# A change to a kernel

A Trainium2 kernel in Tile. Each change is traced through the code before it is run; then its result is given, and at the end why.

## The inputs

From the reference program:

~~~python
D_MODEL = 1024
BATCH = 1
SEQ = 256
DEPTH = 2
N_Q_HEADS = 8
N_KV_HEADS = 2
HEAD_DIM = 128
Q_GROUP = N_Q_HEADS // N_KV_HEADS
ATTN_WIDTH = N_Q_HEADS * HEAD_DIM
KV_WIDTH = N_KV_HEADS * HEAD_DIM
ROPE_AXIS_DIM = HEAD_DIM // 2
ROPE_THETA = 10000.0
GRID_W = 64
Q_BLOCK = 128
LRU_WIDTH = D_MODEL
LRU_BLOCKS = 8
LRU_BLOCK_W = LRU_WIDTH // LRU_BLOCKS
CONV_WIDTH = 4
CONV_PAD_LEFT = 2
CONV_PAD_RIGHT = 1
LRU_C = 8.0
N_BRANCHES = 2
IN_WIDTH = ATTN_WIDTH + 2 * KV_WIDTH + 2 * LRU_WIDTH + N_BRANCHES * D_MODEL
D_FF = 2816
N_EXPERTS = 8
TOP_K = 2
EXPERT_FF = 3584
N_DENSE = (DEPTH + 1) // 2
N_MOE = DEPTH // 2
N_MOD = 6
NORM_EPS = 1e-6
kernel_name = "hybrid_rglru_gqa_axialrope_moe_encoder"
~~~

The reference program's inputs, by name, type and shape:

~~~text
x: float32 [1, 256, 1024]
c: float32 [1, 1024]
w_mod: float32 [2, 1024, 6144]
b_mod: float32 [2, 6144]
w_in: float32 [2, 1024, 5632]
q_norm_gain: float32 [2, 128]
k_norm_gain: float32 [2, 128]
conv_w: float32 [2, 4, 1024]
conv_b: float32 [2, 1024]
lru_w_a: float32 [2, 2, 8, 128, 128]
lru_b_a: float32 [2, 2, 1024]
lru_w_x: float32 [2, 2, 8, 128, 128]
lru_b_x: float32 [2, 2, 1024]
lru_lambda: float32 [2, 2, 1024]
w_o_attn: float32 [2, 1024, 1024]
w_o_lru: float32 [2, 1024, 1024]
w_out: float32 [2, 1024, 1024]
ffn_w_gate: float32 [1, 1024, 2816]
ffn_w_up: float32 [1, 1024, 2816]
ffn_w_down: float32 [1, 2816, 1024]
router_w: float32 [1, 1024, 8]
router_b: float32 [1, 8]
moe_w_gate: float32 [1, 8, 1024, 3584]
moe_w_up: float32 [1, 8, 1024, 3584]
moe_w_down: float32 [1, 8, 3584, 1024]
final_gain: float32 [1024]
~~~

## The kernel

This version passes the check below. Parts that the changes do not touch are left out, as marked.

~~~python
import contextlib
import numpy as np
import concourse.bass as bass
import concourse.tile as tile
from concourse import mybir
from concourse.bass import ds
F32 = mybir.dt.float32
F32R = mybir.dt.float32r
I32 = mybir.dt.int32
U32 = mybir.dt.uint32
AF = mybir.ActivationFunctionType
OP = mybir.AluOpType
AX = mybir.AxisListType
T = 256
D = 1024
ND = D // 128
# ... lines 17 to 19 left out
E_FF = 3584
# ... lines 21 to 27 left out
_ID, _IOTA = 0, 128
NC_ = 256
def trunk(tc, a, out, dbg=None):
    nc = tc.nc
    ctx = contextlib.ExitStack()
    cst = ctx.enter_context(tc.tile_pool(name="cst", bufs=1))
    wts = ctx.enter_context(tc.tile_pool(name="wts", bufs=1))
    act = ctx.enter_context(tc.tile_pool(name="act", bufs=1))
    psp = ctx.enter_context(tc.tile_pool(name="psp", bufs=1, space=bass.MemoryType.PSUM))
    ctx.enter_context(tc.manual_schedule())
    V, S, PE, G = nc.vector, nc.scalar, nc.tensor, nc.gpsimd
# ... lines 39 to 50 left out
    def buf(tag, shape, dt=F32, name=None):
        return act.tile(list(shape), dt, name=name or tag, tag=tag, bufs=BUFS.get(tag, 1))
    def big(name, dt=F32, shape=(128, ND, T)):
        return buf("big", shape, dt, name)
    def pm(name, shape):
        return psp.tile(shape, F32, name=name, tag="m", bufs=4)
    def pd(name, shape):
        return psp.tile(shape, F32, name=name, tag="d", bufs=4)
    def axpy(m, r, w):
        V.scalar_tensor_tensor(out=m, in0=r, scalar=w, in1=m, op0=OP.mult, op1=OP.add)
# ... lines 61 to 67 left out
        V.tensor_tensor(out=lo, in0=src, in1=hi.bitcast(F32), op=OP.subtract)
    class Unit:
# ... lines 70 to 73 left out
        def __init__(self, src, mm_hi, mm_lo, post=None):
            self.src, self.mm_hi, self.mm_lo, self.post = src, mm_hi, mm_lo, post
# ... lines 76 to 78 left out
    class Run:
        def __init__(self, units, raw, wl, nxt=(), carry=((), {}, {}), engs=None, extra={}):
            self.units, self.tag, self.wl, self.nxt, self.engs, self.extra = units, raw, wl, nxt, engs or (ON_V,), extra
            self.la = len(SLOTS[wl]) - 1
            self.pe_at, self.ev_at, self.on, self.last_at = {}, {}, {}, {}
            self.raw, self.hi, self.lo = list(carry[0]), dict(carry[1]), dict(carry[2])
            self.i = 0
# ... lines 86 to 90 left out
        def at(self, u, pe=None, ev=None):
            if pe:
                self.pe_at.setdefault(u, []).append(pe)
            if ev:
                self.ev_at.setdefault(u, []).append(ev)
        def defer(self, pe=None, ev=None, d=1):
            self.at(self.i + d, pe, ev)
        def place(self, j):
            return j - sum(x < j for x in self.extra)
        def ahead(self, i):
            n = len(self.raw)
            while n in self.extra or self.place(n) < self.place(i + self.la + 1) + len(SLOTS[self.tag]):
                n += 1
            return n
        def loads(self, upto):
            while len(self.raw) < min(upto, self.total()):
                j, n = len(self.raw), len(self.units)
                src = self.units[j].src if j < n else self.nxt[j - n]
                if j in self.extra:
                    nc.sync.dma_start(out=self.extra[j], in_=src)
                    self.raw.append(self.extra[j])
                else:
                    self.raw.append(load(src, self.tag, halves=self.halves(j)))
        def halves(self, j):
            return j < len(self.units) and self.units[j].halves
        def make_hi(self, j):
            if j < self.total() and j not in self.hi:
                self.hi[j] = slot("wh")
                for c in ((slice(0, 1024), slice(1024, 2048)) if self.halves(j) else (slice(0, 2048),)):
                    S.copy(self.hi[j][:, c], self.raw[j][:, c])
        def make_lo(self, j):
            if j < self.total() and j not in self.lo:
                self.lo[j] = slot(self.wl)
                for eng, c0, c1 in self.on.get(j, HALVES if self.halves(j) else self.engs[j % len(self.engs)]):
                    eng.tensor_tensor(out=self.lo[j][:, c0:c1], in0=self.raw[j][:, c0:c1],
                                      in1=self.hi[j][:, c0:c1].bitcast(F32), op=OP.subtract)
# ... lines 127 to 132 left out
        def go(self, upto=None):
            upto = len(self.units) if upto is None else upto
            while self.i < upto:
# ... lines 136 to 149 left out
                for f in self.pe_at.pop(i, []):
# ... lines 151 to 154 left out
                for f in self.ev_at.pop(i, []) + self.last_at.pop(i, []):
# ... lines 156 to 161 left out
    xT = act.tile([128, ND, T], F32, name="xT", tag="xT", bufs=1)
    con = cst.tile([128, NC_], F32, name="con")
    ones = cst.tile([128, 128], F32, name="ones")
    V.memset(ones, 1.0)
    eps = cst.tile([128, 1], F32, name="eps")
    V.memset(eps, EPS)
    ident = con[:, _ID:_ID + 128]
    iota = con[:, _IOTA:_IOTA + 128]
    crow = act.tile([128, D], F32, name="crow", tag="row", bufs=1)
    modc = [cst.tile([128, 48], F32, name=f"modc{l}") for l in range(2)]
    class Mod:
        def __init__(self, l, i):
            self.l, self.i = l, i
            self.c = modc[l][:, 4 * i:4 * i + 4]
            self.r = [None, None]
        def load1(self, hv, q=None, tag="mod", halves=False):
            self.r[hv] = load(a["w_mod"][self.l, self.i, hv], tag, q, halves)
        def cols(self, j):
            return self.r[j // 2][:, (j % 2) * D:(j % 2 + 1) * D], self.c[:, j:j + 1]
        def sum(self, j):
            r, c = self.cols(j)
            V.scalar_tensor_tensor(out=r, in0=r, scalar=1.0, in1=crow, op0=OP.mult, op1=OP.mult, accum_out=c)
        def mul(self, j):
            r, c = self.cols(j)
            G.tensor_tensor(out=r, in0=r, in1=crow, op=OP.mult)
        def add(self, j):
            r, c = self.cols(j)
# ... lines 189 to 196 left out
    def mod_task(run, u0, m, n, tag="mod"):
        run.at(u0 - 1, ev=lambda: m.load1(0, G, tag))
        if tag != "mod1":
            run.at(u0 - 1, ev=lambda: m.load1(1, G, tag))
# ... lines 201 to 203 left out
        if tag == "mod1":
            run.at(u0 + 2, ev=lambda: m.load1(1, G, tag))
# ... lines 206 to 210 left out
    def rsqrt(y, x, scale, eng=V, tag="rq"):
        n = x.shape[1]
        m = buf(tag + "m", [128, 8])[:, 0:n]
        u = buf(tag + "u", [128, 8])[:, 0:n]
        V.tensor_scalar(m, x, scale, EPS, op0=OP.mult, op1=OP.add)
        yi = y.bitcast(I32)
        V.tensor_scalar(yi, m.bitcast(I32), 1, None, op0=OP.logical_shift_right)
        V.tensor_scalar(yi, yi, -1.0, float(0x5f3759df), op0=OP.mult, op1=OP.add)
        for _ in range(3):
# ... lines 220 to 227 left out
    class Norm:
        def __init__(self, bank=pd, rw=None):
            self.p, self.bank, self.rw, self.begun = None, bank, rw, False
        def square(self, f):
            sq = buf("t1k", [128, T], name="sq")
            S.activation(sq, xT[:, f, :], AF.Square)
            return sq
        def pair(self, f):
            sq = buf("t2k", [128, 2, T], name="sq2")
            S.activation(sq, xT[:, f:f + 2, :], AF.Square)
            return sq
        def mm(self, o, lhsT, rhs, last):
            if self.p is None:
                self.p = self.bank("ssq", [128, 9, 2])
            PE.matmul(o(self.p), lhsT, rhs, start=not self.begun, stop=last, skip_group_check=True)
            self.begun = True
        def sums(self, sq, last=False):
            for t in range(2):
                self.mm(lambda p: p[:, 8, t:t + 1], sq[:, t * 128:(t + 1) * 128], ones[:, 0:1], last)
# ... lines 247 to 262 left out
        def scale(self, bank):
            self.root()
            dg = buf("t1k", [128, 2, 128], name="dg")
            V.tensor_tensor(out=dg, in0=ident[:, None, :].to_broadcast([128, 2, 128]),
                            in1=self.rs[:, :, None].to_broadcast([128, 2, 128]), op=OP.mult)
            self.rb = bank("rb", [128, T])
            PE.matmul(self.rb, ones, dg.rearrange("p t n -> p (t n)"), start=True, stop=True)
        def split(self, l, sh, sc):
            self.hh, self.hl = big("hh", F32R), big("hl", F32R)
            self.part(l, sh, sc, range(ND), 9)()
            return self.hh, self.hl
        def part(self, l, sh, sc, fs, late=4, room=None):
            prev = []
            def low():
                f, h = prev.pop(0)
# ... lines 278 to 282 left out
            for f in fs:
                if room is None and f % 2 == 0:
                    two = buf("t2k", [128, 2, T], name="h")
                h = room[:, f, :] if room is not None else two[:, f % 2, :]
# ... lines 287 to 293 left out
    def unit_T(src, x, use, last=False, new=False):
        st = {}
        kw = dict(skip_group_check=True)
        def part(fs, w, parts, first):
            w = w.rearrange("p (k f) -> p k f", k=ND)
            for k in range(ND):
                for f in fs:
                    for v, xv in enumerate(parts):
                        PE.matmul(st["p"][f][:, 0, :], w[:, k, f * 128:(f + 1) * 128], xv[:, k, :],
                                  start=(f == fs[0] and k == 0 and v == 0 and first), stop=(not first and k == ND - 1), **kw)
        def mm_hi(w):
            st["w"] = w
            if last:
                st["p"] = [pm("gt", [128, 1, T]), pm("gt", [128, 1, T])]
            else:
                p = pm("gt", [128, 2, T])
# ... lines 310 to 328 left out
    def units_tok(src, x, use):
        st = {}
        def half(hv):
            def go(w, parts, first, last):
                for kk in range(4):
                    for t in range(2):
                        for v, xv in enumerate(parts):
                            PE.matmul(st["p"][t], xv[:, 4 * hv + kk, t * 128:(t + 1) * 128], w[:, kk * 512:(kk + 1) * 512],
                                      start=(first and kk == 0 and v == 0), stop=(last and kk == 3))
            def mm_hi(w):
                if hv == 0:
                    st["p"] = [pm("gk", [128, 512]) for _ in range(2)]
# ... lines 341 to 346 left out
    def mixer(l, nrm, run, U):
# ... lines 348 to 350 left out
        units = run.units
        def h():
            return M["hh"], M["hl"]
        def tiny():
            lam = vec[:, vb + _LAM:vb + _LAM + 16]
            sp = buf("rt", [128, 6, 16], name="sp")
# ... lines 357 to 375 left out
        def tables():
            cs = buf("t2k", [128, 2, 256], name="cs")
            gn = buf("t1k", [128, 2, 128], name="gn")
# ... lines 379 to 382 left out
            for g in range(2):
                for t in range(2):
                    ts = slice(t * 128, (t + 1) * 128)
# ... lines 386 to 391 left out
        def use_xr(b):
            def use(p):
                if b == 0:
                    M["xc"] = buf("big2", [128, ND, T], name="xc")
                xr = buf("t1k", [128, T], name="xr")
                S.copy(xr, p[:, 1, :])
# ... lines 398 to 407 left out
        def lru(hf, u_load, u_gate, u_root, u_scan):
# ... lines 409 to 412 left out
            def gate_pe(e, j):
                def go():
                    p = K["p", e, j] = pd("gate", [128, 2, T])
                    for g in range(2):
                        PE.matmul(p[:, g, :], K["w"][:, g, e, j, :], M["xc"][:, n0 + j, :], start=True, stop=True)
                return go
            def gate_ev(e, j):
                def go():
                    if j == 0:
                        tri = big("tri", F32, (128, 2, 4, T))
# ... lines 423 to 431 left out
                    if j == 3:
                        xc = M["xc"][:, n0:n0 + 4, :]
                        G.tensor_tensor(out=ti, in0=ti, in1=xc, op=OP.mult)
                        G.tensor_tensor(out=ti, in0=ti, in1=xc, op=OP.add)
# ... lines 436 to 441 left out
            def scan(e):
                def go():
                    tr, ti, la = K[e]
                    if hf == 0 and e == 0:
                        M["hs"] = big("hs")
# ... lines 447 to 454 left out
                    else:
                        V.tensor_tensor_scan(out=tr.rearrange("p n t -> p (n t)")[:, ::-1], data0=af[:, ::-1],
                                             data1=uf[:, ::-1], initial=0.0, op0=OP.mult, op1=OP.add)
                        G.tensor_tensor(out=hs, in0=hs, in1=tr, op=OP.add)
# ... lines 459 to 469 left out
        def rope(p, n, g, t, ss):
            sq = buf("t2k", [128, n, 128], name="qsq")
            o = buf("t2k", [128, n, 128], name="qr")
            u = buf("t2k", [128, n, 128], name="qu")
            ts = slice(t * 128, (t + 1) * 128)
# ... lines 475 to 480 left out
            V.tensor_tensor(out=o, in0=p3, in1=tab[:, g, 0, ts][:, None, :].to_broadcast([128, n, 128]), op=OP.mult)
            for s in range(2):
                V.tensor_tensor(out=u5[:, :, :, s, :], in0=p5[:, :, :, 1 - s, :],
                                in1=s4[:, :, s, :][:, None, :, :].to_broadcast([128, n, 2, 32]), op=OP.mult)
            G.tensor_tensor(out=o, in0=o, in1=u, op=OP.add)
            V.tensor_reduce(out=ss, in_=sq, axis=AX.X, op=OP.add)
            return o
        def use_kv(p):
# ... lines 489 to 493 left out
            for t in range(2):
                os.append(rope(p[t][:, 0:256], 2, 1, t, sm[:, 2 * t:2 * t + 2]))
                S.copy(M["vt"][:, t, :], p[t][:, 256:512])
            rk = buf("rsk", [128, 4])
            rsqrt(rk, sm, 1.0 / 128, G, "rp")
            for t in range(2):
                G.tensor_tensor(out=os[t], in0=os[t], in1=rk[:, 2 * t:2 * t + 2][:, :, None].to_broadcast([128, 2, 128]), op=OP.mult)
            def pe():
                M["kp"] = pd("kTp", [128, 2, T])
                for t in range(2):
                    for g in range(2):
                        PE.transpose(M["kp"][:, g, t * 128:(t + 1) * 128], os[t][:, g, :], ident)
            run.defer(pe, lambda: S.copy(M["kT"], M["kp"]), d=2)
        def use_q(c):
            def use(p):
                if c == 0:
                    M["qT"] = big("qT")
                sq = buf("smq", [128, 2, 4])
                def one(t):
                    o = rope(p[t], 4, 0, t, sq[:, t, :])
                    P = {}
                    def pe():
                        P["p"] = pd("qTp", [128, 4, 128])
                        for j in range(4):
                            PE.transpose(P["p"][:, j, :], o[:, j, :], ident)
                    def ev():
                        S.copy(M["qT"][:, 4 * c:4 * c + 4, t * 128:(t + 1) * 128], P["p"])
                        if t == 1:
                            r = M["rq", c] = buf("rsq", [128, 8])
                            rsqrt(r, sq.rearrange("p t h -> p (t h)"), 1.0 / 128, G, "rp")
                            G.tensor_scalar(r, r, 128.0 ** -0.5, None, op0=OP.mult)
                    run.defer(pe, ev, d=2)
                one(0)
                run.defer(ev=lambda: one(1))
            return use
        def heads(h0, u):
# ... lines 530 to 532 left out
            def scores():
                for n in hs:
                    H["s", n] = pd("score", [128, 2, T])
                    for t in range(2):
                        PE.matmul(H["s", n][:, t, :], M["qT"][:, h0 + n, t * 128:(t + 1) * 128], M["kT"][:, g, :],
                                  start=True, stop=True)
            def softmax():
                sc = buf("sc", [128, 3, 2, 2])
                rq = M["rq", c].rearrange("p (t h) -> p t h", t=2)[:, :, h0 % 4:h0 % 4 + 2]
                for n in hs:
                    V.tensor_reduce(out=sc[:, 0, :, n], in_=H["s", n], axis=AX.X, op=OP.max)
                V.scalar_tensor_tensor(out=sc[:, 1], in0=sc[:, 0], scalar=-1.0, in1=rq, op0=OP.mult, op1=OP.mult)
                for n in hs:
                    pr = H["p", n] = buf("t2k", [128, 2, T], name="pr")
# ... lines 547 to 553 left out
                G.tensor_tensor(out=p, in0=p, in1=sc[:, 2, :, 1:2].to_broadcast([128, 2, T]), op=OP.mult)
            def turn_pe():
                for n in hs:
                    H["t", n] = pm("prT", [128, 2, T])
                    for t in range(2):
                        for k in range(2):
                            PE.transpose(H["t", n][:, k, t * 128:(t + 1) * 128],
                                         H["p", n][:, t, k * 128:(k + 1) * 128], ident)
            def turn_ev():
                for n in hs:
                    H["pT", n] = buf("t2k", [128, 2, T], name="pT")
                    S.copy(H["pT", n], H["t", n])
            def values_pe():
                H["y"] = pd("yat", [128, 2, T])
                for n in hs:
                    for k in range(2):
                        PE.matmul(H["y"][:, n, :], M["vt"][:, k, g * 128:(g + 1) * 128], H["pT", n][:, k, :],
                                  start=(k == 0), stop=(k == 1))
            def values_ev():
                if h0 == 0:
                    M["ah"], M["al"] = big("ah", F32R), buf("big2", [128, ND, T], F32R, "al")
# ... lines 575 to 578 left out
        def use_gate(n, b):
            def use(p):
                if b == 0:
                    M[n] = big(n)
                S.activation(M[n][:, 2 * b:2 * b + 2, :], p, AF.Tanh, scale=0.5)
            return use
        def use_xg(b):
            def use(p):
                if b == 0:
                    M["yh"], M["yl"] = big("yh", F32R), big("yl", F32R)
                fs = slice(2 * b, 2 * b + 2)
                ge = buf("t2k", [128, 2, T], name="ge")
# ... lines 591 to 599 left out
        def use_oattn(b):
            def use(p):
                if b == 0:
                    M["mh"], M["ml"] = big("mh", F32R), big("ml", F32R)
                fs = slice(2 * b, 2 * b + 2)
# ... lines 605 to 609 left out
        n2 = Norm(rw=(lambda: R["rw"]) if l else None)
        def use_out(b):
            sq = [None, None]
            def one(p, j):
                f = 2 * b + j
                V.scalar_tensor_tensor(out=xT[:, f, :], in0=p, scalar=modcol(l, 2, f),
                                       in1=xT[:, f, :], op0=OP.mult, op1=OP.add)
            def pe():
                if b == 3:
                    n2.sums(M["sq"][:, 0, :])
                for j in range(2):
                    n2.route(2 * b + j)
                    if b == 3:
                        n2.sums(sq[j], j == 1)
            def use(p):
                one(p[:, 0, :], 0)
                one(p[:, 1, :], 1)
# ... lines 627 to 629 left out
                else:
                    G.tensor_tensor(out=M["sq"], in0=M["sq"], in1=s2, op=OP.add)
                if b == 2:
                    G.tensor_tensor(out=M["sq"][:, 0, :], in0=M["sq"][:, 0, :], in1=M["sq"][:, 1, :], op=OP.add)
                run.defer(pe, d=0)
            def use_last(p, j):
                one(p[:, 0, :], j)
# ... lines 637 to 652 left out
        def pre():
            if l:
                nrm.scale(pd)
                nrm.split(1, 0, 1)
            M["hh"], M["hl"] = nrm.hh, nrm.hl
        units[U].pre = pre
# ... lines 659 to 677 left out
    def ffn(nrm, run, U):
        M = {}
        NB = D_FF // 256
        units = run.units
        n1 = Norm(pm)
# ... lines 683 to 688 left out
        def use_up(b):
            def use(p):
                sg = buf("t2k", [128, 2, T], name="sg")
                Ah, Al = (buf("t2k", [128, 2, T], F32R, "A" + v) for v in "hl")
# ... lines 693 to 695 left out
                M["A", b] = Ah, Al
            return use
        def unit_down(b):
            st = {}
            last = b == NB - 1
            def go(v, w, i, dt):
                PE.matmul(M["dac"][dt // 2][:, dt % 2, :], w[:, i * D + dt * 128:i * D + (dt + 1) * 128],
                          M["A", b][v][:, i, :], start=(v == 0 and not st.get("lo") and b == 0 and i == 0 and dt % 2 == 0),
                          stop=(last and i == 1 and bool(st.get("lo"))), skip_group_check=True)
            def mm_hi(w):
                if b == 0:
                    M["dac"] = [pd("dacc", [128, 2, T]) for _ in range(4)]
# ... lines 708 to 752 left out
        def pre():
            nrm.scale(pd)
            M["hh"], M["hl"] = nrm.split(0, 3, 4)
        units[U].pre = pre
# ... lines 757 to 759 left out
    NF = E_FF // 512
    PAIR = 12 * NF
    BLOCKS = NE // 2 * PAIR
    def steps_of(names):
        return [(t[0], t[1], int(t[2:]), b) for t in names for b in range(2 if t[1] == "i" else 1)]
    TOGETHER = ["Ai0", "Bi0"]
    for s_ in range(1, NF):
        TOGETHER += [f"Ai{s_}", f"Ad{s_ - 1}", f"Bi{s_}", f"Bd{s_ - 1}"]
    TOGETHER[-1:] = [f"Ad{NF - 1}", f"Bd{NF - 2}", f"Bd{NF - 1}"]
    TOGETHER = steps_of(TOGETHER)
    ALONE = ["Ai0"]
    for s_ in range(1, NF):
# ... lines 772 to 777 stand in the diff
    def in_order(g):
        X, *u = TOGETHER[g % PAIR // 2]
        return block(2 * (g // PAIR) + (X == "B"), *u, g % 2)
    def ring(g):
        return R["ring"][g % R["size"]]
    def fetch_moe(upto):
        while R["n"] < min(upto, BLOCKS):
            nc.sync.dma_start(out=ring(R["n"]), in_=in_order(R["n"]))
            R["n"] += 1
    def router_dve():
        rw = vec[:, _VR:_VR + 64].rearrange("p (k e) -> p k e", k=ND)
        t = buf("t1k", [128, 8, 8], name="rwt")
        c = buf("rwc", [128, 8])
        V.tensor_tensor(out=t.rearrange("p e k -> p k e"), in0=rw,
                        in1=modc[1][:, 24:32][:, :, None].to_broadcast([128, 8, 8]), op=OP.mult)
        V.tensor_reduce(out=c, in_=t, axis=AX.X, op=OP.add)
        V.tensor_tensor(out=rw, in0=rw, in1=modc[1][:, 32:40][:, :, None].to_broadcast([128, 8, 8]), op=OP.mult)
        R["rw"] = rw
        R["c"] = c
    def router_pe():
        R["p"] = pd("rbias", [128, 8])
        PE.matmul(R["p"], ones, R["c"], start=True, stop=True)
    def router_ev():
        R["b"] = buf("rb", [128, 8])
        V.tensor_tensor(out=R["b"], in0=R["p"], in1=rbrow, op=OP.add)
    def begin0():
        tri = buf("t1k", [128, 128], name="tri")
        nc.sync.dma_start(out=tri, in_=a["tri"])
# ... lines 806 to 811 stand in the diff
    def begin():
        R["ring"] += raws[:3] + [place3(F32)]
        fetch_moe(7)
    def begin2():
        R["acc"] = big("acc", F32, (128, 2, D))
        R["rows"] = {(t, 0): to_rows(t, 0) for t in range(2)}
        for t in range(2):
            V.tensor_copy(R["acc"][:, t, 0:512], R["rows"][t, 0])
    def to_rows(t, q):
        p = pm("rows", [128, 4, 128])
        for j in range(4):
            PE.transpose(p[:, j, :], xT[:, 4 * q + j, t * 128:(t + 1) * 128], ident)
        return p.rearrange("p a b -> p (a b)")
    def moe(nrm):
        tri, all1 = R["tri"][:, 0:128], R["tri"][:, 128:256]
        acc, th = R["acc"], big("th", F32, (128, 2, D))
        for t in range(2):
            R["rows"][t, 1] = to_rows(t, 1)
        for n in ("wh0", "wh1", "wh2", "wl0", "wl1"):
            R["ring"].append(wts.tile([128, 2048], F32, name=n + "r", tag=n, bufs=1))
        R["ring"] += [big("ring", F32, (128, 2048)) for _ in range(2)]
        R["ring"].append(buf("big2", [128, 2048], F32, "ring2"))
        assert len(R["ring"]) == R["size"]
        fetch_moe(R["size"])
        nrm.root()
        for q in range(2):
            for t in range(2):
                S.activation(th[:, t, q * 512:(q + 1) * 512], R["rows"][t, q], AF.Identity, scale=nrm.rs[:, t:t + 1])
        for t in range(2):
            S.copy(acc[:, t, 512:], R["rows"][t, 1])
        lg = buf("lg", [128, 2, 8])
        rt = buf("rt", [128, 2, 8, 8])
        mx, sel, cw, pos, m1, pos2 = (rt[:, :, j, :] for j in range(6))
# ... lines 845 to 847 left out
        def f1(t):
            V.scalar_tensor_tensor(out=lg[:, t, :], in0=nrm.p[:, 0:8, t], scalar=nrm.rs[:, t:t + 1], in1=R["b"],
# ... lines 850 to 856 left out
        def f5(t):
            V.tensor_scalar(sel[:, t, :], iota[:, 0:8], fx[:, t, 0:1], None, op0=OP.is_equal)
            V.tensor_scalar(m1[:, t, :], iota[:, 0:8], fx[:, t, 1:2], None, op0=OP.is_equal)
        tmr = R["tri"][:, 256:272].rearrange("p (t e) -> p t e", t=2)
# ... lines 861 to 865 left out
        pp = pd("posp", [128, 3, 8])
        PE.matmul(pp[:, 0, :], tri, tmr[:, 0, :], start=True, stop=True)
        PE.matmul(pp[:, 1, :], all1, tmr[:, 0, :], start=True, stop=False)
        PE.matmul(pp[:, 1, :], tri, tmr[:, 1, :], start=False, stop=True)
        PE.matmul(pp[:, 2, :], all1, tmr[:, 0, :], start=True, stop=False)
        PE.matmul(pp[:, 2, :], all1, tmr[:, 1, :], start=False, stop=True)
        V.tensor_tensor(out=pw[:, :, 1:2], in0=mx[:, :, 1:2], in1=mx[:, :, 0:1], op=OP.subtract)
        S.activation(pw[:, :, 1:2], pw[:, :, 1:2], AF.Exp)
        S.activation(buf("sqt", [128, 1]), eps, AF.Silu)
        ci = buf("ci", [128, 8], I32)
        V.scalar_tensor_tensor(out=pos, in0=pp[:, 0:2, :], scalar=1.0, in1=tmr.bitcast(F32), op0=OP.add, op1=OP.mult)
        V.tensor_scalar(pos, pos, -1.0, None, op0=OP.add)
# ... lines 878 to 884 stand in the diff
                V.tensor_scalar(oh[:, t, :], iota, (pos2 if second else pos)[:, t, e:e + 1], None, op0=OP.is_equal)
            return oh
        def gather(oh, x, q):
            p = pm("gat", [128, 4, 128])
            for j in range(4):
                k = 4 * q + j
                for t in range(2):
                    PE.matmul(p[:, j, :], th[:, t, k * 128:(k + 1) * 128], oh[:, t, :], start=(t == 0), stop=(t == 1))
            def ev():
                for j in range(4):
# ... lines 895 to 903 left out
        class Flow:
            def __init__(self):
                self.units, self.pe_at, self.ev_at, self.i = [], {}, {}, 0
            def at(self, u, pe=None, ev=None):
                if pe:
                    self.pe_at.setdefault(u, []).append(pe)
                if ev:
                    self.ev_at.setdefault(u, []).append(ev)
            def defer(self, pe=None, ev=None, d=1):
                self.at(self.i + d, pe, ev)
            def gather(self, u, e, x, second=False):
                st = {}
                self.at(u, ev=lambda: st.update(o=pick(e, second)))
                for q in range(2):
                    self.at(u + 1 + q, lambda q=q: st.update({q: gather(st["o"], x, q)}), lambda q=q: st[q]())
            def go(self, raw):
                for i, u in enumerate(self.units):
                    self.i = i
                    u(raw(i))
                    for f in self.pe_at.pop(i, []) + self.ev_at.pop(i, []):
# ... lines 924 to 966 stand in the diff
                else:
                    self.flow.defer(pe, ev)
# ... lines 969 to 989 stand in the diff
                        for t in range(2):
                            PE.transpose(p[:, t, :], ow[:, t].rearrange("p r s -> p (r s)"), ident)
                        S.copy(Sw[:, place + g], p)
# ... lines 993 to 1008 stand in the diff
                    cc = slice(c * 512, (c + 1) * 512)
                    V.tensor_tensor(out=acc[:, t, cc], in0=acc[:, t, cc], in1=p[c], op=OP.add)
                    if self.e == NE - 1:
                        finish(t, c)
            def end(self):
                self.rows()
                p = [self.scatter(t, pm) for t in range(2)]
                for t in range(2):
                    self.add(t, p[t])
        fs = buf("fs", [128, 2, 2])
        fgrow = th[:, 0, :]
        def finish(t, c):
            cc = slice(c * 512, (c + 1) * 512)
            S.activation(buf("t2k", [128, 512], name="fsq"), acc[:, t, cc], AF.Square, accum_out=fs[:, t, c:c + 1])
            if c == 0:
                G.tensor_tensor(out=acc[:, t, cc], in0=acc[:, t, cc], in1=fgrow[:, cc], op=OP.mult)
        def gate_row(flow):
            dg = {}
            def diag(q):
                dg[q] = [buf("t1k", [128, 2, 128], name="dg") for _ in range(2)]
                for j in range(4):
                    V.tensor_scalar(dg[q][j // 2][:, j % 2, :], ident, modcol(1, 5, 4 * q + j), None, op0=OP.mult)
# ... lines 1031 to 1051 stand in the diff
            if p + 1 < NE // 2:
                f.gather(12, 2 * p + 2, x_of(2 * p + 2))
                f.gather(18, 2 * p + 3, x_of(2 * p + 3))
            else:
                f.at(4, ev=lambda: nc.sync.dma_start(out=fgrow, in_=a["final_gain"][None, :].partition_broadcast(128)))
# ... lines 1057 to 1063 stand in the diff
                f.at(last + 1 + t, lambda t=t: st.update({t: A.scatter(t, pm)}), lambda t=t: A.add(t, st[t]))
            base, size = PAIR * p, R["size"]
            def raw(i):
                fetch_moe(base + 2 * i + size)
                return [ring(base + 2 * i + h) for h in range(2)]
            f.go(raw)
            fetch_moe(base + PAIR + size)
# ... lines 1071 to 1077 stand in the diff
                for q in range(2):
                    gather(o, xbig[:, e % 2], q)()
            f.at(ALONE.index(("A", "d", NF - 3, 0)), X.backs(0))
            st = {"n": 0}
            def raw(i):
                while st["n"] < min(2 * i + R["size"], 2 * len(ALONE)):
                    nc.sync.dma_start(out=ring(base + st["n"]), in_=block(e, *ALONE[st["n"] // 2][1:], st["n"] % 2))
                    st["n"] += 1
                return [ring(base + 2 * i + h) for h in range(2)]
            f.go(raw)
            X.end()
        def general(p, groups):
            base = PAIR * p
            if p == 0:
                f = Flow()
                f.units = [lambda raw: None] * 9
                f.gather(0, 1, x_of(1))
                gate_row(f)
                f.go(lambda i: None)
            if p + 1 < NE // 2:
                for e in (2 * p + 2, 2 * p + 3):
                    o = pick(e)
                    for q in range(2):
                        gather(o, x_of(e), q)()
            else:
                nc.sync.dma_start(out=fgrow, in_=a["final_gain"][None, :].partition_broadcast(128))
# ... lines 1104 to 1133 stand in the diff
        V.tensor_scalar(pw[:, :, 0:1], pw[:, :, 1:2], 1.0, None, op0=OP.add)
        V.reciprocal(pw[:, :, 0:1], pw[:, :, 0:1])
        V.tensor_tensor(out=pw[:, :, 1:2], in0=pw[:, :, 1:2], in1=pw[:, :, 0:1], op=OP.mult)
        for t in range(2):
            V.tensor_scalar(cw[:, t, :], sel[:, t, :], pw[:, t, 0:1], None, op0=OP.mult)
            V.scalar_tensor_tensor(out=cw[:, t, :], in0=m1[:, t, :], scalar=pw[:, t, 1:2], in1=cw[:, t, :],
                                   op0=OP.mult, op1=OP.add)
        for p in range(NE // 2):
            n0 = R["n"]
# ... lines 1143 to 1159 stand in the diff
        fr.root(ss)
        for t in range(2):
            to = out[0, t * 128:(t + 1) * 128, :]
            S.activation(acc[:, t, 0:512], acc[:, t, 0:512], AF.Identity, scale=fr.rs[:, t:t + 1])
            nc.sync.dma_start(out=to[:, 0:512], in_=acc[:, t, 0:512])
            V.scalar_tensor_tensor(out=acc[:, t, 512:], in0=acc[:, t, 512:], scalar=fr.rs[:, t:t + 1], in1=fgrow[:, 512:],
                                   op0=OP.mult, op1=OP.mult)
            nc.sync.dma_start(out=to[:, 512:], in_=acc[:, t, 512:])
    nc.sync.dma_start(out=crow, in_=a["c"].partition_broadcast(128))
    start = [Mod(0, i) for i in range(4)]
# ... lines 1170 to 1174 left out
    n1 = Norm(pm)
# ... lines 1176 to 1179 left out
    for n, (u, k, tag) in enumerate(MODS):
        mod_task(run, u, Mod(0, 4 + n), k, tag)
    for n, (l, i) in enumerate([(0, 10), (0, 11), (1, 0), (1, 1), (1, 2), (1, 3), (1, 4), (1, 5)]):
        mod_task(run, MIX + 1 + 4 * n - (n == 7), Mod(l, i), 3)
    for n, (u, k, tag) in enumerate(MODS):
        mod_task(run, MIX + FFN + u, Mod(1, 6 + n), k, tag)
    n1.hh, n1.hl = big("hh", F32R), big("hl", F32R)
    c0, c1, c2, c3 = (start[i] for i in (0, 2, 1, 3))
# ... lines 1188 to 1195 left out
    for j in range(4):
        c0.sum(j)
# ... lines 1198 to 1200 left out
    run.units[0].halves = True
    run.loads(1)
    c0.done()
    c1.done()
    sq = big("sq")
    S.activation(sq, xT, AF.Square)
    G.tensor_tensor(out=sq[:, 0:4, :], in0=sq[:, 0:4, :], in1=sq[:, 4:8, :], op=OP.add)
# ... lines 1208 to 1213 left out
    n1.scale(pm)
# ... lines 1215 to 1223 left out
    run.on[0] = [(G, 0, 1024), (G, 1024, 2048)]
# ... lines 1225 to 1245 left out
def _by_cols(w):
    b = w.shape[:-2]
    w = w.reshape(b + (ND, 128, w.shape[-1] // 256, 256))
    return np.ascontiguousarray(np.moveaxis(w, -2, -4).swapaxes(-3, -2)).reshape(b + (-1, 128, 2048))
def _by_depth(w):
    b = w.shape[:-2]
    w = w.reshape(b + (2, 4, 128, w.shape[-1] // 512, 512))
    return np.ascontiguousarray(np.moveaxis(w, -2, -5).swapaxes(-3, -2)).reshape(b + (-1, 2, 128, 2048))
def _by_depth_n(w):
    b = w.shape[:-2]
    w = w.reshape(b + (-1, 4, 128, 2, 512))
    return np.ascontiguousarray(np.moveaxis(w, -2, -4).swapaxes(-3, -2)).reshape(b + (-1, 2, 128, 2048))
def _by_rows(w):
    b = w.shape[:-2]
    w = w.reshape(b + (w.shape[-2] // 256, 2, 128, D))
# ... lines 1261 to 1264 left out
def _layout(inputs):
# ... lines 1266 to 1285 left out
    arrays["vecs"] = np.concatenate(parts, axis=1)
# ... lines 1287 to 1292 left out
    pos = np.arange(T)
    inv = np.exp(np.float32(-np.log(10000.0)) * (np.float32(2.0) * np.arange(32, dtype=np.float32) / np.float32(64))).astype(np.float32)
    ang = np.stack([(pos // GRID_W).astype(np.float32)[:, None] * inv, (pos % GRID_W).astype(np.float32)[:, None] * inv], 1)
    cos = np.cos(ang.astype(np.float64))[:, :, None, :] * np.ones((1, 1, 2, 1))
# ... lines 1297 to 1301 left out
def kernel(**inputs):
# ... lines 1303 to 1306 left out
    aps = {n: nc.dram_tensor(f"in_{n}_dram", v.shape, mybir.dt.from_np(v.dtype), kind="ExternalInput").ap()
# ... lines 1308 to 1313 left out
~~~

## The check

Each version is built for the chip and then run in the instruction-level simulator with its race detector on. The run must end, and the outputs must be finite and agree with the reference within bounds. A version can fail by a data race, a semaphore race, a deadlock, NaN or inf, wrong values, a read of memory that it has not written, or a refusal by the build. The simulator fills memory that was never written with NaN and refuses most reads of bytes that still belong to an earlier tile. Tile gives a tile its slot at its first write; tiles of one tag take their slots in the order in which the code first writes them, while other ready work may be reordered; a deadlock over slots is found when the kernel is built. The race detector takes semaphore waits and drains, with what follows from them, as order. Queue order serves between TensorE's matmuls and transposes, except in the row-tile case below; on another engine it does not order a compute instruction's write after an earlier compute instruction's read, whatever the distance. It also counts as data races, when nothing orders them, two engines on one PSUM bank and 32-partition quadrant, reads included; two matmuls from different row tiles of one tiling mode into one bank and quadrant; and two Pool instructions in which different Q7 cores both read or both write the same 16 partitions, the cores being counted from each operand's start partition. A wait on an engine's compute instruction covers its earlier compute instructions. Most reads of SBUF or PSUM bytes last written under another tensor's name are refused, padding included.

## Change 1, to the kernel above

~~~diff
--- before.py
+++ after.py
@@ -772,6 +772,8 @@
         ALONE += [f"Ai{s_}", f"Ad{s_ - 1}"]
     ALONE = steps_of(ALONE + [f"Ad{NF - 1}"])
     assert 2 * len(TOGETHER) == PAIR and 4 * len(ALONE) == PAIR
+    WAYS = [(2, 2), (3, 2), (4, 2), (5, 1), (6, 2)]
+    NW = len(WAYS)
     R = {"ring": [], "n": 0}
     def block(e, kind, s, b, i):
         return a[("moe_w_gate", "moe_w_up")[i]][e, 2 * s + b] if kind == "i" else a["moe_w_down"][e, s, i]
@@ -806,6 +808,12 @@
         R["tri"] = buf("t2k", [128, 272], F32R, name="trir")
         G.tensor_copy(R["tri"][:, 0:128], tri)
         G.tensor_copy(R["tri"][:, 128:256], ones)
+        wy = R["ways"] = buf("wy", [128, 3, NW + 1])
+        for i, (qa, qb) in enumerate(WAYS):
+            for j, v in enumerate((32.0 * qa, 32.0 * qb, float(i))):
+                G.memset(wy[:, j, i:i + 1], v)
+        for j, v in enumerate((512.0, 512.0, float(NW))):
+            G.memset(wy[:, j, NW:], v)
         R["ring"] += raws[4:]
         R["size"] = 15
         fetch_moe(3)
@@ -878,7 +886,8 @@
         xs = [big("xs", F32, (128, 2, ND, 128)) for _ in range(2)]
         xbig = act.tile([128, 2, ND, 128], F32, name="xbig", tag="xT", bufs=1)
         Sw = big("Sw", F32, (128, 4, 2, 128))
-        g2h = act.tile([128, 512], F32, name="g2h", tag="row", bufs=1)
+        g2 = act.tile([128, 768], F32, name="g2h", tag="row", bufs=1)
+        g2h, g2q = g2[:, 0:512], g2[:, 512:768]
         def pick(e, second=False):
             oh = buf("t1k", [128, 2, 128], name="oh")
             for t in range(2):
@@ -924,43 +933,55 @@
                         f()
                 assert not self.pe_at and not self.ev_at
         class Expert:
-            def __init__(self, e, n, flow):
-                self.e, self.n, self.flow = e, n, flow
+            def __init__(self, e, q, flow):
+                self.e, self.flow = e, flow
+                self.size = [64] * (q // 2) + [32] * (q % 2)
+                self.n = len(self.size)
                 self.E, self.A, self.Y = {}, {}, None
             def x(self, g, k):
                 x = x_of(self.e) if g < 2 else xbig[:, self.e % 2]
-                return x[:, k, g % 2 * 64:g % 2 * 64 + 64]
+                return x[:, k, g % 2 * 64:g % 2 * 64 + self.size[g]]
+            def cols(self, g):
+                return 8 * self.size[g]
+            def places(self, g):
+                z, n = self.size[g], self.cols(g)
+                return [(slice(z * i, z * i + z), i * n // 512, slice(i * n % 512, i * n % 512 + n)) for i in range(128 // z)]
             def unit(self, kind, s, b):
                 return (lambda raw: self.unit_in(s, b, raw)) if kind == "i" else lambda raw: self.unit_down(s, b, raw)
             def unit_in(self, s, b, raw):
                 w = [r.rearrange("p (k f) -> p k f", k=4) for r in raw]
                 if b == 0:
-                    self.E[s] = [pm("egu", [128, 512]) for _ in range(self.n)]
+                    self.E[s] = [pm("egu", [128, self.cols(g)]) for g in range(self.n)]
                 for kk in range(4):
                     k = 4 * b + kk
                     for g in range(self.n):
-                        for m in range(2):
-                            PE.matmul(self.E[s][g][64 * m:64 * m + 64, :], self.x(g, k), w[m][:, kk, :],
+                        for h, m, cc in self.places(g):
+                            PE.matmul(self.E[s][g][h, :], self.x(g, k), w[m][:, kk, cc],
                                       start=(k == 0), stop=(k == ND - 1))
                 if b == 1:
                     self.flow.defer(ev=lambda: self.silu(s), d=0)
             def silu(self, s):
                 As, pt = [], []
-                for E in self.E.pop(s):
-                    A = buf("t2k", [64, 512], name="A")
+                for g, E in enumerate(self.E.pop(s)):
+                    A = buf("t2k", [64, self.cols(g)], name="A")
                     S.activation(A, E[0:64, :], AF.Silu)
                     V.tensor_tensor(out=A, in0=A, in1=E[64:128, :], op=OP.mult)
                     As.append(A)
                 at = self.A[s] = buf("t4k", [128, self.n, 4, 64], name="AT")
                 def pe():
                     for A in As:
-                        p = pm("aT", [128, 4, 64])
-                        for j in range(4):
+                        nj = A.shape[1] // 128
+                        p = pm("aT", [128, nj, 64])
+                        for j in range(nj):
                             PE.transpose(p[:, j, :], A[:, j * 128:(j + 1) * 128], ident[0:64, 0:64])
                         pt.append(p)
                 def ev():
                     for g, p in enumerate(pt):
-                        S.copy(at[:, g], p)
+                        if self.size[g] == 64:
+                            S.copy(at[:, g], p)
+                        else:
+                            S.copy(at[:, g, :, 0:32].rearrange("p (h j) s -> p j h s", h=2),
+                                   p.rearrange("p j (h s) -> p j h s", h=2))
                 if self.n > 3:
                     pe()
                     ev()
@@ -969,21 +990,22 @@
             def unit_down(self, s, b, raw):
                 w = [r.rearrange("p (j n) -> p j n", j=4) for r in raw]
                 if s == 0:
-                    self.Y = [pd("Y", [128, 512]) for _ in range(self.n)]
+                    self.Y = [pd("Y", [128, self.cols(g)]) for g in range(self.n)]
                 for j in range(4):
                     for g in range(self.n):
-                        for c in range(2):
-                            PE.matmul(self.Y[g][64 * c:64 * c + 64, :], self.A[s][:, g, j, :], w[c][:, j, :],
+                        for h, c, cc in self.places(g):
+                            PE.matmul(self.Y[g][h, :], self.A[s][:, g, j, 0:self.size[g]], w[c][:, j, cc],
                                       start=(s == 0 and j == 0), stop=(s == NF - 1 and j == 3))
             def backs(self, place):
                 self.place = place
                 pt = []
                 def pe():
                     for g in range(self.n):
-                        ow = buf("t1k", [128, 2, 2, 64], name="ow")
+                        z = self.size[g]
+                        ow = buf("t1k", [128, 2, 128 // z, z], name="ow")
                         c0, e = g % 2 * 64, self.e
                         for t in range(2):
-                            V.tensor_scalar(ow[:, t], iota[:, c0:c0 + 64][:, None, :].to_broadcast([128, 2, 64]),
+                            V.tensor_scalar(ow[:, t], iota[:, c0:c0 + z][:, None, :].to_broadcast([128, 128 // z, z]),
                                             (pos2 if g > 1 else pos)[:, t, e:e + 1], cw[:, t, e:e + 1],
                                             op0=OP.is_equal, op1=OP.mult)
                         p = pm("owT", [128, 2, 128])
@@ -993,16 +1015,16 @@
                 return pe
             def rows(self):
                 self.ys = []
-                for Y in self.Y:
-                    ys = buf("t2k", [128, 512], name="ys")
-                    V.tensor_tensor(out=ys, in0=Y, in1=g2h, op=OP.mult)
+                for g, Y in enumerate(self.Y):
+                    ys = buf("t2k", [128, self.cols(g)], name="ys")
+                    V.tensor_tensor(out=ys, in0=Y, in1=g2h if self.size[g] == 64 else g2q, op=OP.mult)
                     self.ys.append(ys)
             def scatter(self, t, bank):
                 p = [bank("sct", [128, 512]) for _ in range(2)]
                 for g, ys in enumerate(self.ys):
-                    for c in range(2):
-                        h = slice(64 * c, 64 * c + 64)
-                        PE.matmul(p[c], Sw[h, self.place + g, t, :], ys[h, :], start=(g == 0), stop=(g == self.n - 1))
+                    for h, c, cc in self.places(g):
+                        PE.matmul(p[c][:, cc], Sw[h, self.place + g, t, :], ys[h, :], start=(g == 0),
+                                  stop=(g == self.n - 1))
                 return p
             def add(self, t, p):
                 for c in range(2):
@@ -1031,21 +1053,26 @@
             def pe(q):
                 if q == 0:
                     dg["p"] = pm("g2", [128, 4, 128])
+                    dg["q"] = pm("g2", [128, 2, 128])
                 for j in range(4):
                     PE.matmul(dg["p"][64 * q:64 * q + 64, j, :], ones[:, 0:64], dg[q][j // 2][:, j % 2, :],
                               start=True, stop=True)
+                for j in range(4):
+                    c = 32 * (2 * q + j // 2)
+                    PE.matmul(dg["q"][c:c + 32, j % 2, :], ones[:, 0:32], dg[q][j // 2][:, j % 2, :], start=True, stop=True)
             for q in range(2):
-                flow.at(4 + 3 * q, ev=lambda q=q: diag(q))
-                flow.at(5 + 3 * q, lambda q=q: pe(q))
-            flow.at(8, ev=lambda: S.copy(g2h, dg["p"].rearrange("p a b -> p (a b)")))
-        def together(p, n):
+                flow.at(4, ev=lambda q=q: diag(q))
+                flow.at(5, lambda q=q: pe(q))
+            flow.at(5, ev=lambda: S.copy(g2h, dg["p"].rearrange("p a b -> p (a b)")))
+            flow.at(5, ev=lambda: S.copy(g2q, dg["q"].rearrange("p a b -> p (a b)")))
+        def together(p, qa, qb):
             f = Flow()
-            X = {"A": Expert(2 * p, n, f), "B": Expert(2 * p + 1, 1, f)}
+            X = {"A": Expert(2 * p, qa, f), "B": Expert(2 * p + 1, qb, f)}
             f.units = [X[x].unit(kind, s, b) for x, kind, s, b in TOGETHER]
             if p == 0:
                 f.gather(0, 1, x_of(1))
                 gate_row(f)
-            if n > 2:
+            if qa > 4:
                 o = pick(2 * p, True)
                 for q in range(2):
                     gather(o, xbig[:, 0], q)()
@@ -1057,7 +1084,7 @@
                 f.at(PAIR // 2 - 2, ev=lambda: S.activation(buf("sqt", [128, 1]), eps, AF.Sqrt))
             last = max(i for i, u in enumerate(TOGETHER) if u[0] == "A")
             f.at(TOGETHER.index(("A", "d", NF - 3, 0)), X["A"].backs(0))
-            f.at(TOGETHER.index(("B", "d", NF - 3, 0)), X["B"].backs(n))
+            f.at(TOGETHER.index(("B", "d", NF - 3, 0)), X["B"].backs(X["A"].n))
             A, st = X["A"], {}
             f.at(last, ev=A.rows)
             for t in range(2):
@@ -1071,7 +1098,7 @@
             X["B"].end()
         def alone(e, n, base):
             f = Flow()
-            X = Expert(e, n, f)
+            X = Expert(e, 2 * n, f)
             f.units = [X.unit(kind, s, b) for _, kind, s, b in ALONE]
             if n > 2:
                 o = pick(e, True)
@@ -1104,30 +1131,33 @@
                 S.activation(buf("sqt", [128, 1]), eps, AF.Sqrt)
             for i in range(2):
                 e = 2 * p + i
-                with tc.If(groups[i] > (13 if i == 0 else 1)) as many:
+                with tc.If(groups[i] > (NW + 1 if i == 0 else 1)) as many:
                     alone(e, 4, base + 42 * i)
                 with many.Else():
-                    with tc.If(groups[i] > (12 if i == 0 else 0)) as two:
+                    with tc.If(groups[i] > (NW if i == 0 else 0)) as two:
                         alone(e, 2, base + 42 * i)
                     with two.Else():
                         alone(e, 1, base + 42 * i)
             R["n"] = base + PAIR
             fetch_moe(base + PAIR + R["size"])
-        gr = rt[:, 0, 6:8, 0:4]
         pc = pp[:, 2, :].rearrange("p (e two) -> p two e", two=2)
+        gr = rt[:, 0, 6, :].rearrange("p (two e) -> p two e", two=2)
+        wn = buf("wn", [128, 2, 4, NW + 1])
         for i in range(2):
-            V.tensor_scalar(gr[:, i, :], pc[:, i, :], 64.0, None, op0=OP.is_gt)
-            for c in (128.0, 192.0):
-                V.scalar_tensor_tensor(out=gr[:, i, :], in0=pc[:, i, :], scalar=c, in1=gr[:, i, :], op0=OP.is_gt, op1=OP.add)
-        way = rt[:, 1, 6, 0:4]
-        V.scalar_tensor_tensor(out=way, in0=gr[:, 1, :], scalar=3.0, in1=gr[:, 0, :], op0=OP.mult, op1=OP.add)
-        V.tensor_scalar(way, way, 3.0, 4.0, op0=OP.min, op1=OP.mult)
+            V.tensor_tensor(out=wn[:, i], in0=pc[:, i, :][:, :, None].to_broadcast([128, 4, NW + 1]),
+                            in1=R["ways"][:, i, :][:, None, :].to_broadcast([128, 4, NW + 1]), op=OP.is_gt)
+        V.tensor_tensor(out=wn[:, 0], in0=wn[:, 0], in1=wn[:, 1], op=OP.max)
+        V.scalar_tensor_tensor(out=wn[:, 0], in0=wn[:, 0], scalar=100.0,
+                               in1=R["ways"][:, 2, :][:, None, :].to_broadcast([128, 4, NW + 1]), op0=OP.mult, op1=OP.add)
+        V.tensor_scalar(gr, pc, 64.0, None, op0=OP.is_gt)
+        V.scalar_tensor_tensor(out=gr, in0=pc, scalar=128.0, in1=gr, op0=OP.is_gt, op1=OP.add)
+        V.tensor_tensor(out=wn[:, 0, :, NW], in0=wn[:, 0, :, NW], in1=gr[:, 0, :], op=OP.add)
         cv = ci.rearrange("p (e two) -> p two e", two=2)
-        V.tensor_tensor(out=cv[:, 0, :], in0=way, in1=gr[:, 0, :], op=OP.add)
+        V.tensor_reduce(out=cv[:, 0, :], in_=wn[:, 0], axis=AX.X, op=OP.min)
         V.tensor_copy(cv[:, 1, :], gr[:, 1, :])
         oh0 = pick(0)
         evs = [gather(oh0, x_of(0), q) for q in range(2)]
-        cnt = nc.values_load_multi_w_load_instructions(ci[0:1, :], min_val=0, max_val=16)[1]
+        cnt = nc.values_load_multi_w_load_instructions(ci[0:1, :], min_val=0, max_val=NW + 2)[1]
         for f in evs:
             f()
         V.tensor_scalar(pos2, pos, -128.0, None, op0=OP.add)
@@ -1143,17 +1173,19 @@
             def branch(f, *args):
                 R["n"] = n0
                 f(p, *args)
-            way_p = cnt[2 * p]
-            with tc.If(way_p > 3) as more:
-                with tc.If(way_p > 7) as yet:
-                    with tc.If(way_p > 11) as other:
+            def choose(w0, w1):
+                if w1 - w0 == 1:
+                    if w0 == NW:
                         branch(general, cnt[2 * p:2 * p + 2])
-                    with other.Else():
-                        branch(together, 3)
-                with yet.Else():
-                    branch(together, 2)
-            with more.Else():
-                branch(together, 1)
+                    else:
+                        branch(together, *WAYS[w0])
+                    return
+                mid = (w0 + w1) // 2
+                with tc.If(cnt[2 * p] > mid - 1) as more:
+                    choose(mid, w1)
+                with more.Else():
+                    choose(w0, mid)
+            choose(0, NW + 1)
         fr = Norm()
         ss = buf("rs", [128, 2])
         V.tensor_tensor(out=ss, in0=fs[:, :, 0], in1=fs[:, :, 1], op=OP.add)
~~~

### Trace

1. Hunks in order.
- `WAYS` and `NW` = 5 are added.
- `begin0` writes a [128,3,6] tile `wy` with Pool memsets.
- The "row" tile becomes 768 wide, split into `g2h` and `g2q`.
- `Expert` takes `q` quarters. `size` lists groups of 64, with one of 32 when q is odd. `cols` is 512 or 256, and `places` lists 2 or 4 partition slices.
- `unit_in`, `silu`, `unit_down`, `backs`, `rows` and `scatter` follow `places` (tags m, d, t1k, t2k, t4k).
- `gate_row` makes a second m bank and moves both diagonals to unit 4 and both matmul sets to unit 5.
- `together` takes `qa, qb`; `alone` passes `2 * n`; `general` uses new thresholds.
- The way is now computed through `wn`, and a binary tree of `If` blocks picks it.

2. `wy`: columns 0 to 4 are memset for each j, and `wy[:, j, NW:]` fills column 5. All 18 columns are written before `R["ways"]` is read. Rows are 64,96,128,160,192,512; 64,64,64,32,64,512; and 0 to 5. Initialisation is complete.

3. Way selection. Is a wrong way possible? `wn[:,0]` is 1 where A's count exceeds 32qa, and the max with `wn[:,1]` adds B's test. Times 100 plus the index, the minimum is the first fitting way. Counts never reach 512, so entry 5 always offers 5. `gr[:,0]` adds 0, 1 or 2 to it, giving 5 to 7. The load limit is `NW + 2` = 7. In `general`, `> 6` gives many, `> 5` gives two, otherwise one. Here `pc` is the only PSUM tensor input of each instruction. Values agree.

4. Tree: `choose(0,6)` splits at 3 with `cnt > 2`, then (0,3) at 1, (1,3) at 2, (3,6) at 4 and (4,6) at 5. Each leaf is one way and leaf 5 is `general`. Every value 0 to 7 reaches its leaf.

5. `places` for size 32: n = 256, giving (0:32, c 0, 0:256), (32:64, c 0, 256:512), (64:96, c 1, 0:256), (96:128, c 1, 256:512). For size 64 it gives (0:64, 0, 0:512) and (64:128, 1, 0:512), the old layout.

6. `unit_in` with size 32: the output is `E[g][32i:32i+32, :]`, 256 columns, and the stationary operand `self.x(g,k)` is [128,32]. The contraction spans all 128 rows, so there is one row tile and four column tiles. Each writes its own quadrant, so one `start=True` does not clear another. The Trainium skill (PSUM page) makes the zero region bank × quadrants written. Nothing clashes here.

7. `silu`: partitions 0:32 hold gate features 0:256, 32:64 hold 256:512, and 64:128 hold the up half. After transposing, `p[f,j,32h+s]` is feature 256h+128j+f. The view `(h j) s -> p j h s` puts it at index 2h+j. The unwritten columns 32:64 of `at` are never read, because `unit_down` uses `0:self.size[g]`. No NaN from there.

8. `unit_down`: `Y` partition block i holds output columns 256i to 256i+255, again with 128-row contraction. `g2q` block 2q+j//2 holds gate columns 128(4q+j) at half j%2, which is the same mapping. Every byte of `g2` is written by the two copies before `rows`. Values match.

9. `gate_row` banks: could five m tiles be live? Unit 4 is Ai1 b0, so with `qa` 5 or 6 it holds three "egu" tiles. At unit 5, `pe(0)` takes `dg["p"]` and then `dg["q"]`, the fifth of four slots. The `ev_at[5]` list has the two gate copies first, then `silu(1)`. If ScalarE kept code order, `S.copy(g2h...)` would wait for `pe(1)`, queued behind the blocked write, with the releasing Silu behind that copy. But Silu needs only E, already written, and other ready work may be reordered ahead. So a deadlock is possible but not established. The t1k count needed for four `dg` tiles is in omitted lines.

10. `backs`: `ow` is [128,2,4,32] for size 32, 256 elements as before. The transpose puts slot s at partitions 32i+s for each t, matching the four row blocks of `ys`. The operands of `scatter` are laid out correctly.

11. `scatter`: which row tiles write which bank? The line is `PE.matmul(p[c][:, cc], Sw[h, self.place + g, t, :], ys[h, :], ...)`. Now `h` is the contraction range, so its start is the row tile. Size 64: rows 0:64 write `p[0]` and rows 64:128 write `p[1]`, two banks. Size 32: i=0, rows 0:32, writes `p[0][:, 0:256]`; i=1, rows 32:64, writes `p[0][:, 256:512]`. Both outputs cover all 128 partitions of the same bank. i=2 and i=3 do the same in `p[1]`.

12. Does anything order that pair? They are consecutive TensorE instructions with no wait or other engine's result between them. `ys` and `Sw` are ready for both at once. The Trainium skill (PSUM page) says different row tiles may not access one bank at the same time, and that two such writes in one tiling mode into one bank × quadrant raise a collision; disjoint columns do not help. TensorE queue order does not serve across row tiles. Both use 32-row, 128-column tiling, so the pair is exactly the excluded one. This does not close.

13. Is it reached? Any odd `qa` or `qb` reaches it: way (3,2) or (5,1). There are 256 tokens × 2 choices over 8 experts, averaging 64 per expert. Way (3,2) needs an even expert with 65 to 96 tokens and its odd partner at most 64. That is an ordinary count for one of four pairs. The actual counts are not printed.

14. Start flags in that scatter: for q=3, g=0 starts both full banks and g=1 accumulates with `start=False`. For q=1, the second start clears bits in a bank whose first half is already finished. Arithmetic in order would be right.

15. Weighing: selection, layouts and initialisation hold. The slot cycle at unit 5 depends on scheduling freedom. The 32-row scatter pairs into one bank have no order in every run that takes an odd way. The forecast is a data race in `scatter`, with a build deadlock next in likelihood.

Verdict before the run: it fails with a data race (chance of passing: 12 in 100).

### Result

The version deadlocked.

~~~text
DeadlockException: Deadlock detected!
Tile dg_11350 (needed by I-11353, InstTensorScalarPtr from kernel.py::1052) is waiting for a slot of tag 't1k' of pool 'act' (bufs=3); all of that tag's slots are held by dg_11343, dg_11344, dg_11349.
Tile g2_11383 (needed by I-11388, InstMatmult from kernel.py::1062) is waiting for a slot of tag 'm' of pool 'psp' (bufs=4); all of that tag's slots are held by egu_11311, egu_11312, egu_11313, g2_11382.
If the tiles on a line above must be live at the same time, raise bufs= for their tag or give some of them another tag.
  line 1342, in kernel: with tile.TileContext(nc) as tc:
~~~

## Trying a fix

Step 9 found this in `gate_row`: three `egu` and `g2_11382` fill m's four slots against `g2_11383`; `dg_11350` is a fourth t1k tile against `bufs=3`. The repair tried here is to stagger both diagonals past unit 6. Steps 11 and 12 leave a second fault, `scatter`'s 32-row pairs, mended too.

~~~diff
--- before.py
+++ after.py
@@ -1017,13 +1017,18 @@
                 self.ys = []
                 for g, Y in enumerate(self.Y):
-                    ys = buf("t2k", [128, self.cols(g)], name="ys")
-                    V.tensor_tensor(out=ys, in0=Y, in1=g2h if self.size[g] == 64 else g2q, op=OP.mult)
+                    ys = buf("t2k", [128, 512], name="ys")
+                    if self.size[g] == 64:
+                        V.tensor_tensor(out=ys, in0=Y, in1=g2h, op=OP.mult)
+                    else:
+                        V.memset(ys, 0.0)
+                        for h, c, cc in self.places(g):
+                            V.tensor_tensor(out=ys[h, cc], in0=Y[h, :], in1=g2q[h, :], op=OP.mult)
                     self.ys.append(ys)
             def scatter(self, t, bank):
                 p = [bank("sct", [128, 512]) for _ in range(2)]
                 for g, ys in enumerate(self.ys):
-                    for h, c, cc in self.places(g):
-                        PE.matmul(p[c][:, cc], Sw[h, self.place + g, t, :], ys[h, :], start=(g == 0),
-                                  stop=(g == self.n - 1))
+                    for c in range(2):
+                        h = slice(64 * c, 64 * c + 64)
+                        PE.matmul(p[c], Sw[h, self.place + g, t, :], ys[h, :], start=(g == 0), stop=(g == self.n - 1))
                 return p
             def add(self, t, p):
@@ -1062,8 +1067,8 @@
                     PE.matmul(dg["q"][c:c + 32, j % 2, :], ones[:, 0:32], dg[q][j // 2][:, j % 2, :], start=True, stop=True)
             for q in range(2):
-                flow.at(4, ev=lambda q=q: diag(q))
-                flow.at(5, lambda q=q: pe(q))
-            flow.at(5, ev=lambda: S.copy(g2h, dg["p"].rearrange("p a b -> p (a b)")))
-            flow.at(5, ev=lambda: S.copy(g2q, dg["q"].rearrange("p a b -> p (a b)")))
+                flow.at(6 + q, ev=lambda q=q: diag(q))
+                flow.at(7 + q, lambda q=q: pe(q))
+            flow.at(8, ev=lambda: S.copy(g2h, dg["p"].rearrange("p a b -> p (a b)")))
+            flow.at(8, ev=lambda: S.copy(g2q, dg["q"].rearrange("p a b -> p (a b)")))
         def together(p, qa, qb):
             f = Flow()
~~~

Units 7 and 8 hold one `egu` beside the two g2 tiles, three of four m slots. `diag(1)` follows `pe(0)`, whose matmuls free its t1k slots. In `scatter` each bank now gets one 64-row tile; zeros in `ys` keep the column halves apart, and its t2k slot stays 2 KiB. The remaining risk is a fault in left-out lines or in the way selection that the build deadlock hid; passing is more likely than not. Chance of passing: 77 in 100.

The patched version passed the check.

The pass confirms that the new units build and that no race is reported; the patched version was not run on a chip. The patch cures the fault. "past unit 6" is false: `flow.at(6 + q, ...)` leaves `diag(0)` at unit 6; `diag(1)` and the first matmuls are at 7. The scatter hunk was not tested alone. It gives up the separate 32-row products and adds a memset and zero products.

## Why change 1 failed

The rule comes from the message: a tile that waits on slots whose holders cannot be released is a deadlock at build. Before the change, one "g2" tile and the spacing `4 + 3 * q` kept both tags within their counts. The second fault falls under the PSUM page's rule that different row tiles may not write one bank at the same time; two column halves do not lift it. The old 64-row products gave each bank one row tile.

On a chip. The build stops while the instructions are being ordered, so no program exists and nothing reaches a chip.

The trace in hindsight. Step 9 reached the fifth "m" tile and the exact cycle, then weakened it with "Silu needs only E, already written, and other ready work may be reordered ahead". It did not weigh `ctx.enter_context(tc.manual_schedule())`; what that call does is not printed, but the deadlock shows that no reordering broke the cycle. It also overlooked a second release: `V.tensor_tensor(out=A, in0=A, in1=E[64:128, :], ...)` is written after both `diag` calls, so the Silu alone frees no "egu" slot. On the Vector engine's code order it stands behind `diag(1)`, which waits for a "t1k" slot that the blocked matmuls of `pe(0)` still have to read. That ties the two lines of the message together.

The "m" count was fully printed: `bufs=4`, three groups in `Expert`, two tiles in `pe`. The "t1k" count of three was indeed left out, but the "m" cycle closes without it if engines keep code order.

Step 15 ranked a simulator race above a build failure, which comes first. The race of steps 11 and 12 was never run, because the build stopped before it. By the row-tile rule the argument stands for the failing version.

To carry over. When a change adds a tile, in PSUM or SBUF, or merges spaced steps into one unit, count live tiles per tag for the largest variant. Where a count exceeds the slots, check whether the releasing instructions stand in code order behind the blocked one, and do not count on reordering to break the cycle.
